# A change to a kernel

A Trainium2 kernel in Tile. Each change is traced through the code before it is run; then its result is given, and at the end why.

## The inputs

From the reference program:

~~~python
D_MODEL = 1024
BATCH = 1
SEQ = 256
DEPTH = 2
GRID_W = 64
CTX_LEN = 256
MIX_W = D_MODEL // 2
N_BRANCH = 4
CHUNK = 128
GMLP_GROUPS = 4
GMLP_GD = MIX_W // GMLP_GROUPS
CONV_W = 31
MLSTM_HEADS = 4
MLSTM_DH = MIX_W // MLSTM_HEADS
QK_CONV = 3
POOL_WINDOWS = (2, 4, 8, 16)
POOL_GD = MIX_W // len(POOL_WINDOWS)
D_FF = 128 * ((8 * D_MODEL // 3 + 127) // 128)
ALPHA = (2 * DEPTH) ** 0.25
BETA = (8 * DEPTH) ** -0.25
LN_EPS = 1e-6
FFN_RES = 0.5
OFF_A = 0
OFF_B = OFF_A + 2 * MIX_W
OFF_C = OFF_B + 2 * MIX_W
OFF_C_GATES = OFF_C + 3 * MIX_W
OFF_C_O = OFF_C_GATES + 4 * MLSTM_HEADS
OFF_D = OFF_C_O + MIX_W
OFF_G = OFF_D + MIX_W
IN_COLS = OFF_G + N_BRANCH * D_MODEL
kernel_name = "hybrid_gated_branch_dit_trunk"
~~~

The reference program's inputs, by name, type and shape:

~~~text
x: float32 [1, 256, 1024]
c: float32 [1, 1024]
ctx: float32 [1, 256, 1024]
c_ctx: float32 [1024]
w_ada: float32 [2, 1024, 9216]
b_ada: float32 [2, 9216]
ln_g: float32 [2, 3, 1024]
ln_b: float32 [2, 3, 1024]
ffn_w_in: float32 [2, 2, 1024, 5632]
ffn_w_out: float32 [2, 2, 2816, 1024]
w_in: float32 [2, 1024, 8720]
b_in: float32 [2, 8720]
gmlp_ln_g: float32 [2, 512]
gmlp_ln_b: float32 [2, 512]
gmlp_ws: float32 [2, 4, 128, 128]
gmlp_bs: float32 [2, 4, 128]
conv_w: float32 [2, 31, 512]
conv_b: float32 [2, 512]
conv_ln_g: float32 [2, 512]
conv_ln_b: float32 [2, 512]
qk_conv_w: float32 [2, 3, 1024]
mlstm_ln_g: float32 [2, 512]
pool_w: float32 [2, 4, 128, 128]
pool_scale: float32 [2, 512]
w_branch: float32 [2, 4, 512, 1024]
w_out: float32 [2, 1024, 1024]
~~~

## The kernel

This version passes the check below. Parts that the changes do not touch are left out, as marked.

~~~python
import math
from contextlib import ExitStack
import numpy as np
import concourse.bass as bass
import concourse.tile as tile
from concourse import mybir
from concourse._compat import with_exitstack
F32 = mybir.dt.float32
F32R = mybir.dt.float32r
AF = mybir.ActivationFunctionType
ALU = mybir.AluOpType
PSUM = bass.MemoryType.PSUM
D = 1024
T = 256
DEPTH = 2
DFF = 2816
NJ = DFF // 128
MW = 512
ALPHA = (2 * DEPTH) ** 0.25
EPS = 1e-6
WINS = (2, 4, 8, 16)
OFF_B = 1024
OFF_C = 2048
OFF_GT = 3584
OFF_O = 3600
OFF_D = 4112
OFF_G = 4624
PARTS = ((0, 6), (6, 14), (14, 22))
LAG = 4
AHEAD = 2
HEAD = 3
PUMPS = ((3, 3), (3, 0), (3, 1))
PLAIN = []
MID = (0, 1, 2)
_COLS = {}
# ... lines 36 to 42 left out
NCOL = _n
ORDER = ('B mD A V mA K O mB mC', 'B mD A V mA K O mB mC')
LEAD = ((-3, -19, -18, -14, -28, -19, -4, 28, 1), (0, -2, 0, 0, -5, 0, 0, 37, -4))
SLOW = (1.2, 1.05)
RR = (3, 2)
CHUNKS = {"A": ("Av", "Au"), "V": ("v",), "O": ("o",)}
MERGE = {"mA": 0, "mB": 1, "mC": 2, "mD": 3}
ROWS = ("bv", "bgv", "gg", "gb", "bs")
@with_exitstack
def trunk_kernel(ctx: ExitStack, tc: tile.TileContext, I: dict, out: bass.AP):
    nc = tc.nc
    const = ctx.enter_context(tc.tile_pool(name="const", bufs=1))
    wp = ctx.enter_context(tc.tile_pool(name="wp", bufs=3))
    xp = ctx.enter_context(tc.tile_pool(name="xp", bufs=8))
    bp = ctx.enter_context(tc.tile_pool(name="bp", bufs=33))
    sp = ctx.enter_context(tc.tile_pool(name="sp", bufs=4))
    psm = ctx.enter_context(tc.tile_pool(name="psm", bufs=5, space=PSUM))
    psx = ctx.enter_context(tc.tile_pool(name="psx", bufs=3, space=PSUM))
    uid = [0]
    def nm(s):
        uid[0] += 1
        return f"{s}{uid[0]}"
    def blk(s="b", dt=F32, w=512):
        return bp.tile([128, 520], dt, tag="b", name=nm(s))[:, :w]
    class Lower:
        def __init__(self, t):
            self.t = t
        def __getitem__(self, i):
            return self.t[i[0], i[1].start - T:i[1].stop - T]
    def blk2(s, cs, dt=F32):
        t = blk(s, dt)
        return (t, Lower(t)) if cs.start else (t, blk(s, dt))
    def mmb(s="mm"):
        return psm.tile([128, 512], F32, tag="mm", name=nm(s))
    def aux(s="ax"):
        return psx.tile([128, 512], F32, tag="ax", name=nm(s))
    def small(w, s="s"):
        return sp.tile([128, w], F32, tag=f"s{w}", name=nm(s))
    V, S, G_ = nc.vector, nc.scalar, nc.gpsimd
    work = {"pe": 0.0, "v": 0.0}
    def size(ap):
        return math.prod(ap.shape[1:])
    def counted(f, fix, per):
        def g(*a, **k):
            work["v"] += fix + per * size(k["out"] if "out" in k else a[0])
            return f(*a, **k)
        return g
    tt, stt = (counted(f, 70, 1.05) for f in (V.tensor_tensor, V.scalar_tensor_tensor))
    ts, scan = counted(V.tensor_scalar, 70, 0.55), counted(V.tensor_tensor_scan, 70, 1.05)
    def mm(o, w, x, **kw):
        n = size(o)
        work["pe"] += n * 1.69 if w.dtype == F32 else max(n * 0.42, 108 if n > 128 else 213)
        nc.tensor.matmul(o, w, x, **kw)
    def act(o, i, f, **kw):
        S.activation(o, i, f, **kw)
    def split(hi, lo, src, scale=None):
        if scale is None:
            act(hi, src, AF.Copy)
            tt(out=lo, in0=src, in1=hi.bitcast(F32), op=ALU.subtract)
        else:
            act(hi, src, AF.Copy, scale=scale)
            stt(out=lo, in0=src, scalar=scale, in1=hi.bitcast(F32), op0=ALU.mult, op1=ALU.subtract)
    def wload(ap, n=1024):
        raw = wp.tile([128, 1024], F32, tag="raw", name=nm("raw"), bufs=4)
        nc.sync.dma_start(raw[:, :n], ap)
        hi = wp.tile([128, 1024], F32R, tag="hi", name=nm("hi"), bufs=4)
        lo = wp.tile([128, 1024], F32R, tag="lo", name=nm("lo"), bufs=4)
        split(hi[:, :n], lo[:, :n], raw[:, :n])
        return hi, lo
    def mm3(ps, wh, wl, xh, xl, start, stop):
        mm(ps, wh, xh, start=start, stop=False)
        mm(ps, wh, xl, start=False, stop=False)
        mm(ps, wl, xh, start=False, stop=stop)
    ident = const.tile([128, 128], F32, name="ident")
    masks = const.tile([128, 2, 128], F32, name="masks")
    def sel(r):
        return ident[0:64, r:r + 1].to_broadcast([64, 128])
    identr = const.tile([128, 64], F32R, name="identr")
    def stack(o, c, src):
        act(o[0:64, c], src[0:64, c], AF.Copy)
        tt(out=o[64:128, c], in0=src[0:64, c], in1=o[0:64, c].bitcast(F32), op=ALU.subtract)
    def spread(o, r, x):
        mm(o, identr[:, r:r + 1].to_broadcast([128, 128]), x, start=True, stop=True)
    ones = {}
    for n in (512, 1024):
        ones[n] = const.tile([128, 128], F32, name=f"ones{n}")
        V.memset(ones[n], 1.0 / n)
    one_row = const.tile([64, T], F32, name="one_row")
    V.memset(one_row, 1.0)
    eps = const.tile([128, 1], F32, name="eps")
    V.memset(eps, EPS)
    cur = {}
    def load_c():
        c = sp.tile([128, 2080], F32, tag="big", name=nm("cbc"), bufs=1)[:, :2 * D]
        for v in range(2):
            q = slice(v * D, v * D + D)
            nc.sync.dma_start(c[:, q], I["cvec"][q].partition_broadcast(128))
            act(c[:, q], c[:, q], AF.Silu)
        cur["c"] = c.rearrange("p (v d) -> p v d", v=2)
        cur["junk"] = sp.tile([128, D], mybir.dt.bfloat16, tag="pd", name=nm("junk"), bufs=6)
    ccol = const.tile([128, 8, 2], F32, name="ccol")
    nc.sync.dma_start(ccol, I["ccol"])
    nc.sync.dma_start(ident, I["ident"])
    for r in (slice(0, 64), slice(64, 128)):
        act(identr[r], ident[r, r], AF.Copy)
    act(ccol, ccol, AF.Silu)
    load_c()
    cols = [const.tile([128, NCOL], F32, name=f"cols{l}") for l in range(DEPTH)]
    pos = const.tile([128, 272], F32, name="pos")
    def col(l, name, i=0, n=1):
        o = _COLS[name][0] + i
        return cols[l][:, o:o + n]
    ah = [const.tile([128, 512], F32, name=f"ah{k}") for k in range(8)]
    mod, gp, bpc, gate = {}, {}, {}, {}
    def mods(l, s):
        m = const.tile([128, 2, 24], F32, name=f"mod{l}{s}")
        mod[l, s] = m
        first = (l, s) == (0, 0)
        order = ([] if first else [c * 8 + k for k in range(8) for c in (1, 0)]) + [16 + k for k in range(8)]
        for n, t in enumerate(order):
            w = wp.tile([128, D], F32, tag="raw", name=nm("ada"), bufs=4)
# ... lines 164 to 166 left out
                                       op0=ALU.mult, op1=ALU.add, accum_out=m[:, v, t:t + 1])
                yield
            if n == 15 and not first:
                g = const.tile([128, 2, 8], F32, name=f"gp{l}{s}")
                b = const.tile([128, 2, 8], F32, name=f"bp{l}{s}")
                pl, pk = (l, s - 1) if s else (l - 1, 2)
                for v in range(2):
                    sc, sh = m[:, v, 8:16], m[:, v, 0:8]
                    tt(out=sh, in0=sh, in1=col(l, "b_ada", s * 24, 8), op=ALU.add)
                    tt(out=sc, in0=sc, in1=col(l, "b_ada", s * 24 + 8, 8), op=ALU.add)
                    stt(out=g[:, v], in0=sc, scalar=1.0, in1=col(pl, "ln_g", pk * 8, 8), op0=ALU.add, op1=ALU.mult)
                    stt(out=b[:, v], in0=sc, scalar=1.0, in1=col(pl, "ln_b", pk * 8, 8), op0=ALU.add, op1=ALU.mult)
                    tt(out=b[:, v], in0=b[:, v], in1=sh, op=ALU.add)
                gp[l, s], bpc[l, s] = g, b
        gt = const.tile([128, 2, 8], F32, name=f"gate{l}{s}")
        for v in range(2):
            tt(out=gt[:, v], in0=m[:, v, 16:24], in1=col(l, "b_ada", s * 24 + 16, 8), op=ALU.add)
        if s != 1:
            ts(out=gt, in0=gt, scalar1=0.5, scalar2=None, op0=ALU.mult)
        gate[l, s] = gt
    bg = []
    def pump(n):
        while n > 0 and bg:
            try:
                next(bg[0])
                n -= 1
            except StopIteration:
                bg.pop(0)
    def finish(g):
        for _ in g:
            pass
        if g in bg:
            bg.remove(g)
    def vcols(s):
        return slice(s * T, s * T + T)
    class Norm:
        def __init__(self, n, tiles, pre=False):
            self.n, self.tiles, self.pre, self.bc = n, tiles, pre, {}
        def arrive(self, m, cs):
            d = self.tiles[m]
            if m == 0:
                p = aux("sh")
                mm(p[:, cs], ones[self.n], d[:, cs], start=True, stop=True)
                self.sh = blk("sh")
                act(self.sh[:, cs], p[:, cs], AF.Copy, scale=self.n / 128.0)
            if m == 0 or not self.pre:
                tt(out=d[:, cs], in0=d[:, cs], in1=self.sh[:, cs], op=ALU.subtract)
            if m == 0 and self.pre:
                for t in self.tiles[1:]:
                    tt(out=t[:, cs], in0=t[:, cs], in1=self.sh[:, cs], op=ALU.subtract)
            sq = blk("sq")
            if m == len(self.tiles) - 1 and self.pre:
                tt(out=sq[:, cs], in0=d[:, cs], in1=d[:, cs], op=ALU.mult)
            else:
                act(sq[:, cs], d[:, cs], AF.Square)
            if m == len(self.tiles) - 2 and self.pre:
                act(sp.tile([128, 1], F32, tag="dmy", name=nm("dmy"), bufs=1), sq[:, cs.start:cs.start + 1], AF.Sqrt)
            if m == 0:
                self.q = sq
            else:
                if m == 1:
                    self.s = blk("lns")
                tt(out=self.q[:, cs], in0=self.q[:, cs], in1=sq[:, cs], op=ALU.add)
                tt(out=self.s[:, cs], in0=(self.tiles[0] if m == 1 else self.s)[:, cs], in1=d[:, cs], op=ALU.add)
        def finish(self, s):
            H = slice(0, 64)
            p = aux("st")
            for i, x in enumerate((self.q, self.s)):
                for q in range(2):
                    mm(p[32 * q:32 * q + 32, i * 128:i * 128 + 128], ones[self.n][:, 0:32],
                                     x[:, s * T + q * 128:s * T + q * 128 + 128], start=True, stop=True)
            e2, mu = p[H, 0:128], p[H, 128:256]
            m = sp.tile([64, 128], F32, tag="lnm", name=nm("lnm"), bufs=2)
            v = sp.tile([64, 128], F32, tag="lnv", name=nm("lnv"), bufs=2)
            b, c = aux("bcm"), aux("bcr")
            act(m, mu, AF.Copy)
            tt(out=v, in0=m, in1=m, op=ALU.mult)
            for q in range(2):
                mm(b[:, q * 128:q * 128 + 128], sel(32 * q), m, start=True, stop=True)
            tt(out=v, in0=e2, in1=v, op=ALU.subtract)
            act(v, v, AF.Sqrt, bias=eps[H])
            V.reciprocal(v, v)
            for q in range(2):
                mm(c[:, q * 128:q * 128 + 128], sel(32 * q), v, start=True, stop=True)
            self.bc[s] = b[:, 0:T], c[:, 0:T]
        def center(self, m, s, o):
            c = vcols(s)
            tt(out=o[:, c], in0=self.tiles[m][:, c], in1=self.bc[s][0], op=ALU.subtract)
        def scale(self, m, s, o):
            c = vcols(s)
            tt(out=o[:, c], in0=o[:, c], in1=self.bc[s][1], op=ALU.mult)
    def xtiles():
        return ([xp.tile([128, 512], F32R, tag="xh", name=nm("xh")) for _ in range(8)],
                [xp.tile([128, 512], F32R, tag="xl", name=nm("xl")) for _ in range(8)])
    def start(mid):
        xh, xl = xtiles()
        g = const.tile([128, 2, 8], F32, name="gp00")
        b = const.tile([128, 8, 2], F32, name="bp00")
        m = const.tile([128, 2, 8], F32, name="sc00")
        p = aux("shift")
        tiles, rows = [], None
        ws = {}
        def load(u):
            ws[u] = [blk("shw") for _ in range(4)]
            for i in range(4):
                nc.sync.dma_start(ws[u][i], I["wshift"][u, i])
        load(0)
        nc.sync.dma_start(cols[0], I["cols"][0])
        nc.sync.dma_start(pos, I["pos"])
        for u in range(4):
            wa = []
            for k in (2 * u, 2 * u + 1):
                wa.append(wp.tile([128, D], F32, tag="raw", name=nm("ada"), bufs=4))
                nc.sync.dma_start(wa[-1], I["wada"][0, 8 + k])
            for k in (2 * u, 2 * u + 1):
                nc.sync.dma_start(ah[k], I["xc"][k])
            if u < 3:
                load(u + 1)
            if u % 2 == 0:
                rows = aux("row")
            r = rows[0:2, (u % 2) * 256:(u % 2) * 256 + 256]
            for i in range(8):
                mm(r, ccol[:, i], ws[u][i // 2][:, (i % 2) * 256:(i % 2) * 256 + 256], start=i == 0, stop=i == 7)
            rs = blk("row")[0:2, 0:256]
            act(rs, r, AF.Copy)
            for k in (2 * u, 2 * u + 1):
                w = wa[k % 2]
                for v in range(2):
                    V.tensor_tensor_reduce(out=cur["junk"], in0=w, in1=cur["c"][:, v], scale=1.0, scalar=0.0,
                                           op0=ALU.mult, op1=ALU.add, accum_out=m[:, v, k:k + 1])
                ts(out=g[:, :, k], in0=m[:, :, k], scalar1=col(0, "b_ada", 8 + k), scalar2=1.0, op0=ALU.add, op1=ALU.add)
                mm(p[:, 2 * k:2 * k + 2], rs[:, (k % 2) * 128:(k % 2) * 128 + 128], ident[0:2, 0:2],
                                 start=True, stop=True)
                act(b[:, k], p[:, 2 * k:2 * k + 2], AF.Identity, bias=col(0, "b_ada", k))
                x3 = ah[k][:, T:].rearrange("p (r c) -> p r c", c=64)
                pk = (pos[:, 4 * k:4 * k + 4].rearrange("p (r c) -> p r c", c=1) if k < 4 else
                      pos[:, 16 + (k - 4) * 64:80 + (k - 4) * 64].rearrange("p (r c) -> p r c", r=1))
                G_.tensor_tensor(out=x3, in0=x3, in1=pk.to_broadcast([128, 4, 64]), op=ALU.add)
                xf = blk("xf")
                for v in range(2):
                    act(xf[:, vcols(v)], ah[k][:, vcols(v)], AF.Identity, scale=g[:, v, k:k + 1], bias=b[:, k, v:v + 1])
                split(xh[k], xl[k], xf)
            if u in MID:
# ... lines 310 to 312 left out
        for k in range(8):
            act(ah[k], ah[k], AF.Copy, scale=ALPHA)
        for l in range(DEPTH):
            for s in range(3):
                a = const.tile([128, 2, 8], F32, name=f"alg{l}{s}")
                ts(out=a[:, 0], in0=col(l, "ln_g", s * 8, 8), scalar1=ALPHA, scalar2=None, op0=ALU.mult)
                ts(out=a[:, 1], in0=col(l, "ln_b", s * 8, 8), scalar1=ALPHA, scalar2=None, op0=ALU.mult)
                alg[l, s] = a
        return xh, xl, tiles
    alg = {}
    class Boundary:
        def __init__(self, nrm, l, s, nl, ns_, keep, rest):
            self.nrm, self.ls, self.nx, self.keep, self.rest = nrm, (l, s), (nl, ns_), keep, rest
            self.xh, self.xl = xtiles()
            self.xf = {}
        def apply(self, v, ks):
            nrm = self.nrm
            c = vcols(v)
            for k in ks:
                z, xf = ah[k], blk("xf")
                if v:
                    self.xf[k] = xf
                nrm.scale(k, v, z)
                act(xf[:, c], z[:, c], AF.Identity, scale=gp[self.nx][:, v, k:k + 1], bias=bpc[self.nx][:, v, k:k + 1])
                split(self.xh[k][:, c], self.xl[k][:, c], xf[:, c])
        def carry(self, v):
            a = alg[self.ls]
            c = vcols(v)
            if v in self.keep:
                for k in range(8):
                    act(ah[k][:, c], ah[k][:, c], AF.Identity, scale=a[:, 0, k:k + 1], bias=a[:, 1, k:k + 1])
        def later(self, order):
            for v in order:
                if v not in self.keep:
                    for k in range(8):
                        self.nrm.center(k, v, ah[k])
                        self.apply(v, range(k, k + 1))
                        yield
        def prep(self, v):
            if v not in self.nrm.bc:
                self.nrm.finish(v)
                for k in range(HEAD):
                    self.nrm.center(k, v, ah[k])
                self.apply(v, range(HEAD))
                for k in range(HEAD, 8):
                    self.nrm.center(k, v, ah[k])
                for w, go in self.rest:
                    go()
                    self.nrm.finish(w)
                self.apply(v, range(HEAD, 8))
            else:
                for k in range(8):
                    self.nrm.center(k, v, ah[k])
                self.apply(v, range(8))
    def ktile(w, k):
        if isinstance(w, list):
            w, k = w[k // 4], k % 4
        return w[:, k * 128:k * 128 + 128]
    def mmk(tiles, xh, xl, c):
        n = len(xh)
        for k in range(n):
            for p, wh, wl in tiles:
                mm3(p[:, c], ktile(wh, k), ktile(wl, k), xh[k][:, c], xl[k][:, c], k == 0, k == n - 1)
    def head_tiles(tiles, bd, order, cs):
        for v in order:
            if cs.start <= v * T:
                bd.prep(v)
                mmk(tiles, bd.xh, bd.xl, vcols(v))
        for v in order:
            if cs.start <= v * T:
                bd.carry(v)
    def out_tiles(load, gh, gl, cs, order, evac, lag):
        n = len(gh)
        for m in range(8 - lag):
            wh, wl = load(m)
            p = mmb()
            mmk([(p, wh, wl)], gh, gl, cs)
            evac(m, p, cs, order)
        late = []
        for m in range(8 - lag, 8):
            wh, wl = load(m)
            late.append((m, mmb(), wh, wl))
        todo = []
        for i, v in enumerate(order if lag else ()):
            def go(v=v):
                for m, p, wh, wl in late:
                    mmk([(p, wh, wl)], gh, gl, vcols(v))
                    evac(m, p, vcols(v), (v,))
            if i:
                todo.append((v, go))
            else:
                go()
        return todo
    def resid(m, ps, l, s, sets):
        for v in sets:
            stt(out=ah[m][:, vcols(v)], in0=ps[:, vcols(v)], scalar=gate[l, s][:, v, m:m + 1],
                in1=ah[m][:, vcols(v)], op0=ALU.mult, op1=ALU.add)
    def ffn_tiles(l, w, js):
        tiles = []
        for j in js:
            for h in range(2):
                wh, wl = wload(I["ffn_in"][l, w, j, h])
                tiles.append((mmb(), wh, wl))
        return tiles
    def first_tiles(n):
        if n < 2:
            return ffn_tiles(0, 0, (n,))
        tiles = []
        for h in range(2):
            raw = wp.tile([128, D], F32, tag="raw", name=nm("raw"), bufs=4)
            nc.sync.dma_start(raw, I["ffn_in"][0, 0, n, h])
            hi, lo = [blk("wh", F32R) for _ in range(2)], [blk("wl", F32R) for _ in range(2)]
            for i in range(2):
                split(hi[i], lo[i], raw[:, i * 512:i * 512 + 512])
            tiles.append((aux() if h else mmb(), hi, lo))
        return tiles
    def ffn(l, w, bd, first, cs, order, np_, nm_=1):
        s = 2 * w
        nrm = Norm(1024, ah, True)
        xh, xl = first[:2] if bd is None else (bd.xh, bd.xl)
        rest = None
        for pi, (j0, j1) in enumerate(PARTS):
            gh, gl = [], []
            j = j0
            while j < j1:
                js = list(range(len(first[2]) // 2 if bd is None else 2)) if j == 0 else [j]
                tiles = first[2] if j == 0 and bd is None else ffn_tiles(l, w, js)
                if j == 0 and bd is not None:
                    head_tiles(tiles, bd, order, cs)
                elif j == 0:
                    mmk(tiles, xh, xl, cs)
                else:
                    for t in tiles:
                        mmk([t], xh, xl, cs)
                for i, jj in enumerate(js):
                    sg = blk("sg")
                    act(sg[:, cs], tiles[2 * i][0][:, cs], AF.Silu)
                    tt(out=sg[:, cs], in0=sg[:, cs], in1=tiles[2 * i + 1][0][:, cs], op=ALU.mult)
                    a, b = blk2("gh", cs, F32R)
                    split(a[:, cs], b[:, cs], sg[:, cs])
                    gh.append(a)
                    gl.append(b)
                    pump(np_)
                j += len(js)
            if pi == 0:
                finish_gate(l, s)
            fin = pi == len(PARTS) - 1
            def evac(m, p, c, vs):
                resid(m, p, l, s, vs)
                if fin:
                    nrm.arrive(m, c)
                pump(nm_)
            rest = out_tiles(lambda m: wload(I["ffn_out"][l, w, m, :, j0 * 128:j1 * 128], (j1 - j0) * 128),
                             gh, gl, cs, order, evac, LAG if fin and len(order) > 1 else 0)
        return nrm, rest
    mgen = {(l, s): mods(l, s) for l in range(DEPTH) for s in range(3)}
    def finish_gate(l, s):
        if (l, s) not in gate:
            finish(mgen[l, s])
    def mixer(l, bd, cs, sets, order):
# ... lines 473 to 475 left out
        def pump():
            while tasks and work["v"] * SLOW[l] < work["pe"] + lead[0]:
                turn[0] += 1
                t = tasks[turn[0] % min(len(tasks), RR[l])]
                try:
                    next(t[2])
                except StopIteration:
                    tasks.remove(t)
        def push(name, g):
            tasks.append((steps.index(name), len(tasks), g))
            tasks.sort(key=lambda t: t[:2])
        def finish(name):
            for t in [t for t in tasks if t[0] <= steps.index(name)]:
                for _ in t[2]:
                    pass
                tasks.remove(t)
        nset = len(sets)
        N = nset * T
        hasctx = 0 in sets
        order_x = [v for v in order if v in sets]
        every = slice(0, 512)
        steps = ORDER[l].split()
        plan = []
        for n in steps:
            if n in MERGE:
                i = MERGE[n]
                for m2 in range(4):
                    plan += [("br", i * 4 + m2), ("G", i * 8 + 2 * m2), ("G", i * 8 + 2 * m2 + 1)]
            elif n in CHUNKS:
                plan += [(g, h) for g in CHUNKS[n] for h in range(4)]
            else:
# ... lines 507 to 509 left out
        def chunk(key):
            n = plan.index(key)
            for x in plan[n:n + 1 + AHEAD]:
                if x not in ready:
                    w = I["w_" + x[0]][l]
                    w = w[x[1] // 4, x[1] % 4] if x[0] == "br" else w[x[1]]
                    if plain(x):
                        ready[x] = wp.tile([128, 1024], F32, tag="raw", name=nm("raw"), bufs=4)
# ... lines 518 to 522 left out
        def plain(key):
            return not hasctx and key in PLAIN
        def inproj(grp, i, c=cs):
            w = chunk((grp, i))
            p = mmb()
            if plain((grp, i)):
                for k in range(8):
                    mm(p[:, c], w[:, k * 128:k * 128 + 128], bd.xf[k][:, c], start=k == 0, stop=k == 7)
                return p
            wh, wl = w
            for k in range(8):
                q = slice(k * 128, k * 128 + 128)
                mm3(p[:, c], wh[:, q], wl[:, q], xh[k][:, c], xl[k][:, c], k == 0, k == 7)
            return p
        def tokproj(grp, toks):
            ps = {t: mmb() for t in toks}
            for i in range(4):
                wh, wl = chunk((grp, i))
                for t in toks:
                    for kk in range(2):
                        k = 2 * i + kk
                        q = slice(kk * 512, kk * 512 + 512)
                        c = slice(t * 128, t * 128 + 128)
                        st, sp_ = k == 0, k == 7
                        mm(ps[t], xh[k][:, c], wh[:, q], start=st, stop=False)
                        mm(ps[t], xl[k][:, c], wh[:, q], start=False, stop=False)
                        mm(ps[t], xh[k][:, c], wl[:, q], start=False, stop=sp_)
            return ps
        def v3(ap):
            return ap.rearrange("p (s t) -> p s t", t=T)
        def padded(w, s="pd"):
            if 2 * w <= 520:
                return blk(s, F32, 2 * w).rearrange("p (s t) -> p s t", t=w)
            t = sp.tile([128, 2, 286], F32, tag="pd", name=nm(s), bufs=6)
            return t[:, :, :w]
        def row(n):
            r = blk("row")
            nc.sync.dma_start(r, I["rows"][l, ROWS.index(n)].partition_broadcast(128))
            return r
        toks = list(range(4)) if hasctx else [2, 3]
        yd = {}
        def pool_in():
# ... lines 565 to 569 left out
            for g in range(4):
                wh, wl = wload(I["w_D"][l, g])
                tiles.append((mmb(), wh, wl))
            head_tiles(tiles, bd, order, cs)
            for g in (3, 2, 1, 0):
                w = WINS[g]
                lo = w // 2
                p = tiles[g][0]
                G_.memset(ph[g][:, :nset, 0:lo], 0.0)
                G_.memset(ph[g][:, :nset, lo + T:w + T], 0.0)
                act(ph[g][:, :nset, lo:lo + T], v3(p[:, cs]), AF.Identity, bias=col(l, "b_d", g))
            pw = blk("pw")
            nc.sync.dma_start(pw, I["pool_w"][l])
            pwh, pwl = blk("pwh", F32R), blk("pwl", F32R)
            split(pwh, pwl, pw)
            def run():
                for g in (3, 2, 1, 0):
                    w, lo = WINS[g], WINS[g] // 2
                    src = ph[g][:, :nset]
                    n, step = T + w, 1
                    tmp = [padded(T + w), padded(T + w)] if w > 2 else None
# ... lines 591 to 621 left out
        def conv_in():
            wv = sp.tile([128, 124], F32, tag="cw", name=nm("cw"), bufs=1)
            ts(out=wv, in0=col(l, "conv_w", 0, 124), scalar1=0.5, scalar2=None, op0=ALU.mult)
            hb = sp.tile([128, 4], F32, tag="chb", name=nm("chb"), bufs=1)
# ... lines 626 to 674 left out
        def gmlp_in():
# ... lines 676 to 692 left out
            def run():
                mv = sp.tile([128, 4, 2], F32, tag="gmv", name=nm("gmv"), bufs=1)
# ... lines 695 to 700 left out
                rs = sp.tile([128, 4], F32, tag="grs", name=nm("grs"), bufs=1)
# ... lines 702 to 724 left out
        KSC = (MW // 4) ** -0.5
        R = slice(0, 64)
        dirs = ((0, slice(0, 32)), (1, slice(32, 64)))
        X = {}
        kq = {}
        def b3(ap):
            return ap.rearrange("p (b t) -> p b t", t=128)
# ... lines 732 to 747 left out
        def gates_v_in():
            raw = wp.tile([128, 1024], F32, tag="raw", name=nm("raw"), bufs=4)
            nc.sync.dma_start(raw[:, :128], I["w_gt"][l])
            hi = wp.tile([128, 1024], F32R, tag="hi", name=nm("hi"), bufs=4)
            lo = wp.tile([128, 1024], F32R, tag="lo", name=nm("lo"), bufs=4)
# ... lines 753 to 766 left out
            vaug = sp.tile([128, 2080], F32, tag="big", name=nm("vaug"), bufs=1).rearrange("p (t h c) -> p t h c", t=4, h=4)
# ... lines 768 to 774 left out
        def rows_run():
            def view(t, r, s, d):
                x = t[r, s * T:s * T + T]
                return x if d == 0 else x[:, ::-1]
# ... lines 779 to 817 left out
            cb = sp.tile([128, 2, 4, 64], F32, tag="colb", name=nm("colb"), bufs=1)
# ... lines 819 to 822 left out
            wc = sp.tile([128, 2, 64], F32, tag="wcols", name=nm("wcols"), bufs=1)
# ... lines 824 to 827 left out
        def kq_in(h):
            conv3("k", h, every, inproj("k", h, every), col(l, "b_k", h))
            conv3("q", h, cs, inproj("q", h), col(l, "b_q", h))
            return head_run(h)
        def head_run(h):
# ... lines 833 to 845 left out
            for d in range(2):
                for st in range(2):
                    mm(pCv[:, d, :129], kwv[:, d, st], vaug[:, st, h, 0:129], start=st == 0, stop=st == 1)
            cst = blk("cst", w=260).rearrange("p (d c) -> p d c", c=130)
            act(cst[:, :, 0:129], pCv[:, :, 0:129], AF.Copy, scale=0.5 * KSC)
            yield
            cf = 0.25 * KSC
            for s in sets:
                o = s * T
                pq = aux("qk")
                for st in range(2):
                    mm(pq[:, st * T:st * T + T], k[:, o + st * 128:o + st * 128 + 128], q[:, o:o + T],
                                     start=True, stop=True)
                qk = blk("qk")
                act(qk, pq, AF.Copy, scale=cf)
                qkv = b3(qk)
                Sx = []
                qw = blk("qw") if s == 1 else None
                for d in range(2):
                    c = 32 * d + h
                    pB = aux("M")
                    spread(pB[:, :T], c, Ms[:, o:o + T])
                    rw = b3(pB[:, :T])
                    mk = blk("mk")
                    mkv = b3(mk[:, :T])
                    tt(out=mkv, in0=rw, in1=masks[:, d:d + 1].to_broadcast([128, 2, 128]), op=ALU.add)
                    Ev = b3(blk("E")[:, :384])
                    mid = (rw[:, 1], 0) if d == 0 else (rw[:, 0], 1)
                    for i, (src, st) in enumerate(((mkv[:, 0], 0), mid, (mkv[:, 1], 1))):
                        act(Ev[:, i], src, AF.Exp, scale=-1.0, bias=cb[:, 0, 2 * s + st, c:c + 1])
                    yield
                    if d == 0:
                        tt(out=Ev[:, 0:2], in0=Ev[:, 0:2], in1=qkv[:, 0:2], op=ALU.mult)
                        tt(out=Ev[:, 2], in0=Ev[:, 2], in1=qkv[:, 3], op=ALU.mult)
                    else:
                        tt(out=Ev[:, 0], in0=Ev[:, 0], in1=qkv[:, 0], op=ALU.mult)
                        tt(out=Ev[:, 1:3], in0=Ev[:, 1:3], in1=qkv[:, 2:4], op=ALU.mult)
                    Sx.append(Ev)
                    if s == 1:
                        pW = aux("w")
                        spread(pW[:, :T], c, ws[:, T:])
                        stt(out=qw[:, d * T:d * T + T], in0=q[:, T:], scalar=0.5, in1=pW[:, :T], op0=ALU.mult, op1=ALU.mult)
                    yield
                for ti in range(2):
                    t = 2 * s + ti
                    pn_ = aux("num")
                    pv = pn_[:, :260].rearrange("p (d c) -> p d c", c=130)
                    for d in range(2):
                        if d == 0:
                            terms = [(0, 0)] if ti == 0 else [(1, 0), (2, 1)]
                        else:
                            terms = [(0, 0), (1, 1)] if ti == 0 else [(2, 1)]
                        ops = [(Sx[d][:, bi], vaug[:, 2 * s + st, h, 0:129]) for bi, st in terms]
                        if s == 1:
                            ops.append((qw[:, d * T + ti * 128:d * T + ti * 128 + 128], cst[:, d, 0:129]))
                        for n, (x, y) in enumerate(ops):
                            mm(pv[:, d, 0:129], x, y, start=n == 0, stop=n == len(ops) - 1)
                    dn = small(2, "dn")
                    em = cb[:, 1, t].rearrange("p (d x) -> p d x", x=32)[:, :, h]
                    stt(out=dn, in0=pv[:, :, 128], scalar=-1.0, in1=em, op0=ALU.mult, op1=ALU.max)
                    tt(out=dn, in0=pv[:, :, 128], in1=dn, op=ALU.max)
                    V.reciprocal(dn, dn)
                    c = slice(h * 128, h * 128 + 128)
                    act(hs[t][:, c], pv[:, 0, 0:128], AF.Copy, scale=dn[:, 0:1])
                    stt(out=hs[t][:, c], in0=pv[:, 1, 0:128], scalar=dn[:, 1:2], in1=hs[t][:, c], op0=ALU.mult, op1=ALU.add)
                    yield
        og = []
        def o_in():
            ob = sp.tile([128, 4], F32, tag="ob", name=nm("ob"), bufs=1)
            ts(out=ob, in0=col(l, "b_o", 0, 4), scalar1=0.5, scalar2=None, op0=ALU.mult)
            for h in range(4):
                po = inproj("o", h)
                og.append(blk("og"))
                act(og[h][:, cs], po[:, cs], AF.Tanh, scale=0.5, bias=ob[:, h:h + 1])
                pump()
        def mlstm_out():
            hs = X["hs"]
            hg = sp.tile([128, 4], F32, tag="hg", name=nm("hg"), bufs=1)
            ts(out=hg, in0=col(l, "mlstm_g", 0, 4), scalar1=0.5, scalar2=None, op0=ALU.mult)
            for t in toks:
                mv = sp.tile([128, 4, 2], F32, tag="hmv", name=nm("hmv"), bufs=2)
                for h in range(4):
                    st = small(6, "hst")
                    V.bn_stats(st, hs[t][:, h * 128:h * 128 + 128])
                    V.bn_aggr(mv[:, h], st)
                rs = small(4, "hrs")
                ts(out=rs, in0=mv[:, :, 1], scalar1=EPS, scalar2=None, op0=ALU.add)
                act(rs, rs, AF.Sqrt)
                V.reciprocal(rs, rs)
                for h in range(4):
                    c = slice(h * 128, h * 128 + 128)
                    ts(out=hs[t][:, c], in0=hs[t][:, c], scalar1=mv[:, h, 0:1], scalar2=rs[:, h:h + 1],
                       op0=ALU.subtract, op1=ALU.mult)
            for h in range(4):
                p = aux("hT")
                c = slice(h * 128, h * 128 + 128)
                for t in toks:
                    nc.tensor.transpose(p[:, t * 128:t * 128 + 128], hs[t][:, c], ident)
                z = blk("yc")
                act(z[:, cs], p[:, cs], AF.Copy, scale=hg[:, h:h + 1])
                stt(out=z[:, cs], in0=og[h][:, cs], scalar=1.0, in1=z[:, cs], op0=ALU.add, op1=ALU.mult)
                yc.append(z)
        mg = []
        hbg = sp.tile([128, 32], F32, tag="hbg", name=nm("hbg"), bufs=1)
        ts(out=hbg, in0=col(l, "b_g", 0, 32), scalar1=0.5, scalar2=None, op0=ALU.mult)
        def merge(i, y, scale):
            first = not mg
            yh, yl = [], []
            for k in range(4):
                a, b = blk2("yh", cs, F32R)
                split(a[:, cs], b[:, cs], y[k][:, cs], scale)
                yh.append(a)
                yl.append(b)
            for m2 in range(4):
                bh, bl = chunk(("br", i * 4 + m2))
                for mm_ in range(2):
# ... lines 962 to 964 left out
                    for k in range(4):
                        c = slice(k * 256 + mm_ * 128, k * 256 + mm_ * 128 + 128)
                        mm3(pp[:, cs], bh[:, c], bl[:, c], yh[k][:, cs], yl[k][:, cs], k == 0, k == 3)
                    th = blk("th")
                    act(th[:, cs], pg[:, cs], AF.Tanh, scale=0.5, bias=hbg[:, i * 8 + m:i * 8 + m + 1])
                    if first:
                        if m % 2 == 0:
                            mg.extend(blk2("mg", cs))
                        stt(out=mg[m][:, cs], in0=th[:, cs], scalar=1.0, in1=pp[:, cs], op0=ALU.add, op1=ALU.mult)
                    else:
                        stt(out=th[:, cs], in0=th[:, cs], scalar=1.0, in1=pp[:, cs], op0=ALU.add, op1=ALU.mult)
                        tt(out=mg[m][:, cs], in0=mg[m][:, cs], in1=th[:, cs], op=ALU.add)
                    pump()
        push("mD", pool_in())
        for n, x in zip(steps, LEAD[l]):
            lead[0] = 1000 * x
            finish(n)
            if n == "B":
                push("mB", conv_in())
                if not hasctx:
                    push("V", bd.later(order))
            elif n == "A":
                push("mA", gmlp_in())
            elif n == "V":
                push("K", gates_v_in())
            elif n == "K":
                for h in range(4):
                    push("mC", kq_in(h))
                    pump()
            elif n == "O":
                o_in()
            else:
                if n == "mC":
                    mlstm_out()
                i = MERGE[n]
                merge(i, (ya, yb, yc, yd)[i], 0.5 if n == "mB" else None)
        gh, gl = [], []
        for k in range(8):
            a, b = blk2("mh", cs, F32R)
            split(a[:, cs], b[:, cs], mg[k][:, cs], 0.5)
            gh.append(a)
            gl.append(b)
        finish_gate(l, 1)
        nrm = Norm(1024, ah, True)
        def evac(m, p, c, vs):
            resid(m, p, l, 1, vs)
            nrm.arrive(m, c)
        rest = out_tiles(lambda m: chunk(("o2", m)), gh, gl, cs, order_x, evac, LAG if nset > 1 else 0)
        return nrm, rest
    full, xonly = slice(0, 512), slice(T, 512)
    order = (1, 0)
    x0 = start(first_tiles)
    bg += [mgen[0, 0], mgen[0, 1], mgen[0, 2]]
    nrm, rest = ffn(0, 0, None, x0, full, order, *PUMPS[0])
    finish(mgen[0, 1])
    finish(mgen[0, 2])
    bd = Boundary(nrm, 0, 0, 0, 1, (0, 1), rest)
    nrm, rest = mixer(0, bd, full, (0, 1), order)
    load_c()
    bd = Boundary(nrm, 0, 1, 0, 2, (0, 1), rest)
    bg += [mgen[1, 0], mgen[1, 1], mgen[1, 2]]
    nrm, rest = ffn(0, 1, bd, None, full, order, *PUMPS[1])
    finish(mgen[1, 0])
    bd = Boundary(nrm, 0, 2, 1, 0, (0, 1), rest)
    nrm, rest = ffn(1, 0, bd, None, full, order, *PUMPS[2])
    finish(mgen[1, 1])
    finish(mgen[1, 2])
    bd = Boundary(nrm, 1, 0, 1, 1, (1,), rest)
    nrm, rest = mixer(1, bd, xonly, (1,), order)
    bd = Boundary(nrm, 1, 1, 1, 2, (1,), rest)
    nrm, rest = ffn(1, 1, bd, None, xonly, (1,), 0, 0)
    nrm.finish(1)
    for k in range(8):
        nrm.center(k, 1, ah[k])
    for k in range(8):
        z, o = ah[k], blk("o")
        nrm.scale(k, 1, z)
        g, b = col(1, "ln_g", 16 + k), col(1, "ln_b", 16 + k)
        if k % 2:
            ts(out=o[:, xonly], in0=z[:, xonly], scalar1=g, scalar2=b, op0=ALU.mult, op1=ALU.add)
        else:
            act(o[:, xonly], z[:, xonly], AF.Identity, scale=g, bias=b)
        nc.sync.dma_start(out[k], o[:, xonly])
def _pos_table():
    q = D // 4
    t = np.arange(T)
    r = (t // 64).astype(np.float32)
    c = (t % 64).astype(np.float32)
    f = np.exp((-math.log(10000.0) * np.arange(q, dtype=np.float32) / np.float32(q)).astype(np.float32)).astype(np.float32)
    er, ec = (r[:, None] * f).astype(np.float32), (c[:, None] * f).astype(np.float32)
    p = np.concatenate([np.sin(er), np.cos(er), np.sin(ec), np.cos(ec)], axis=-1).astype(np.float32)
    p = p.T.reshape(8, 128, 4, 64)
    row, cl = p[:4, :, :, 0], p[4:, :, 0, :]
    return np.concatenate([row.transpose(1, 0, 2).reshape(128, 16), cl.transpose(1, 0, 2).reshape(128, 256)], axis=1)
def _kmaj(w):
    K, n = w.shape
    return w.reshape(K // 128, 128, n // 128, 128).transpose(2, 1, 0, 3).reshape(n // 128, 128, K)
def _layout(a):
    o = {}
    L = DEPTH
# ... lines 1065 to 1071 left out
    o["wshift"] = a["w_ada"][0, :, :D].reshape(4, 2, 128, 4, 256).transpose(3, 0, 2, 1, 4).reshape(4, 4, 128, 512)
    o["ident"] = np.eye(128, dtype=np.float32)
    i = np.arange(128)
    f = np.where(i[None, :] >= i[:, None], 0.0, 1e30)
# ... lines 1076 to 1078 left out
    for w in WINS:
        lo, hi = w // 2, w - 1 - w // 2
        inv.append(1.0 / (np.clip(t + hi + 1, 0, T) - np.clip(t - lo, 0, T)))
    o["invc"] = np.stack(inv).astype(np.float32).reshape(2, 512)
    o["wada"] = a["w_ada"].transpose(0, 2, 1).reshape(L, 72, 128, D)
# ... lines 1084 to 1087 left out
    def grp(c0, n):
        return np.stack([_kmaj(win[l, :, c0:c0 + n]) for l in range(L)])
    def mov(c0):
        return win[:, :, c0:c0 + 512].reshape(L, 4, 2, 128, 512).transpose(0, 1, 3, 2, 4).reshape(L, 4, 128, D)
# ... lines 1092 to 1110 left out
    def put(name, v):
        s, n = _COLS[name]
        cols[:, :, s:s + n] = v.reshape(L, n, 128).transpose(0, 2, 1)
# ... lines 1114 to 1133 left out
def kernel(**inputs):
    import concourse.bacc as _bacc
    from concourse.bass_utils import run_bass_kernel_spmd as _run
    arrays = _layout({k: np.asarray(v) for k, v in inputs.items()})
    nc = _bacc.Bacc("TRN2", target_bir_lowering=False, num_devices=1)
    feeds, aps = {}, {}
    for name, a in arrays.items():
        feeds[f"in_{name}"] = a
        aps[name] = nc.dram_tensor(f"in_{name}", a.shape, mybir.dt.from_np(a.dtype), kind="ExternalInput").ap()
    out = nc.dram_tensor("out_0_dram", (8, 128, T), F32, kind="ExternalOutput").ap()
# ... lines 1144 to 1149 left out
~~~

## The check

Each version is built for the chip and then run in the instruction-level simulator with its race detector on. The run must end, and the outputs must be finite and agree with the reference within bounds. A version can fail by a data race, a semaphore race, a deadlock, NaN or inf, wrong values, a read of memory that it has not written, or a refusal by the build. The simulator fills memory that was never written with NaN and refuses most reads of bytes that still belong to an earlier tile. Tile gives a tile its slot at its first write; tiles of one tag take their slots in the order in which the code first writes them, while other ready work may be reordered; a deadlock over slots is found when the kernel is built. The race detector takes semaphore waits and drains, with what follows from them, as order. Queue order serves between TensorE's matmuls and transposes, except in the row-tile case below; on another engine it does not order a compute instruction's write after an earlier compute instruction's read, whatever the distance. It also counts as data races, when nothing orders them, two engines on one PSUM bank and 32-partition quadrant, reads included; two matmuls from different row tiles of one tiling mode into one bank and quadrant; and two Pool instructions in which different Q7 cores both read or both write the same 16 partitions, the cores being counted from each operand's start partition. A wait on an engine's compute instruction covers its earlier compute instructions. Most reads of SBUF or PSUM bytes last written under another tensor's name are refused, padding included.

## Change 1, to the kernel above

~~~diff
--- before.py
+++ after.py
@@ -115,8 +115,6 @@
         mm(ps, wl, xh, start=False, stop=stop)
     ident = const.tile([128, 128], F32, name="ident")
     masks = const.tile([128, 2, 128], F32, name="masks")
-    def sel(r):
-        return ident[0:64, r:r + 1].to_broadcast([64, 128])
     identr = const.tile([128, 64], F32R, name="identr")
     def stack(o, c, src):
         act(o[0:64, c], src[0:64, c], AF.Copy)
@@ -222,32 +220,36 @@
             if m == len(self.tiles) - 2 and self.pre:
                 act(sp.tile([128, 1], F32, tag="dmy", name=nm("dmy"), bufs=1), sq[:, cs.start:cs.start + 1], AF.Sqrt)
             if m == 0:
-                self.q = sq
+                self.q, self.s = [sq], []
+            elif m == len(self.tiles) - 1 and self.pre and cs.start:
+                self.q.append(sq)
+                self.s.append(d)
             else:
                 if m == 1:
-                    self.s = blk("lns")
-                tt(out=self.q[:, cs], in0=self.q[:, cs], in1=sq[:, cs], op=ALU.add)
-                tt(out=self.s[:, cs], in0=(self.tiles[0] if m == 1 else self.s)[:, cs], in1=d[:, cs], op=ALU.add)
+                    self.s.append(blk("lns"))
+                a, b = self.q[0], self.s[0]
+                tt(out=a[:, cs], in0=a[:, cs], in1=sq[:, cs], op=ALU.add)
+                tt(out=b[:, cs], in0=(self.tiles[0] if m == 1 else b)[:, cs], in1=d[:, cs], op=ALU.add)
         def finish(self, s):
-            H = slice(0, 64)
-            p = aux("st")
-            for i, x in enumerate((self.q, self.s)):
-                for q in range(2):
-                    mm(p[32 * q:32 * q + 32, i * 128:i * 128 + 128], ones[self.n][:, 0:32],
-                                     x[:, s * T + q * 128:s * T + q * 128 + 128], start=True, stop=True)
-            e2, mu = p[H, 0:128], p[H, 128:256]
-            m = sp.tile([64, 128], F32, tag="lnm", name=nm("lnm"), bufs=2)
-            v = sp.tile([64, 128], F32, tag="lnv", name=nm("lnv"), bufs=2)
+            n, cs = self.n, vcols(s)
             b, c = aux("bcm"), aux("bcr")
-            act(m, mu, AF.Copy)
-            tt(out=v, in0=m, in1=m, op=ALU.mult)
-            for q in range(2):
-                mm(b[:, q * 128:q * 128 + 128], sel(32 * q), m, start=True, stop=True)
+            for i, x in enumerate(self.s):
+                mm(b[:, 0:T], ones[n], x[:, cs], start=i == 0, stop=i == len(self.s) - 1)
+            ops = [(j, x, t) for i in range(len(self.q)) for j, x in ((0, self.q[i]), (1, self.s[i])) for t in range(2)]
+            for i, (j, x, t) in enumerate(ops):
+                o, k = T + 4 * j + 2 * t, s * T + t * 128
+                mm(c[:, o:o + 2], x[:, k:k + 128], ones[n][:, 0:2], start=i == 0, stop=i == len(ops) - 1)
+            e2, mu = c[:, T:T + 4], c[:, T + 4:T + 8]
+            v = sp.tile([128, 4], F32, tag="lnv", name=nm("lnv"), bufs=2)
+            act(v, mu, AF.Square)
             tt(out=v, in0=e2, in1=v, op=ALU.subtract)
-            act(v, v, AF.Sqrt, bias=eps[H])
+            act(v, v, AF.Sqrt, bias=eps)
             V.reciprocal(v, v)
-            for q in range(2):
-                mm(c[:, q * 128:q * 128 + 128], sel(32 * q), v, start=True, stop=True)
+            dg = blk("dg")
+            for t in range(2):
+                ts(out=dg[:, t * 128:t * 128 + 128], in0=ident, scalar1=v[:, 2 * t:2 * t + 1], scalar2=float(n),
+                   op0=ALU.mult, op1=ALU.mult)
+            mm(c[:, 0:T], ones[n], dg[:, 0:T], start=True, stop=True)
             self.bc[s] = b[:, 0:T], c[:, 0:T]
         def center(self, m, s, o):
             c = vcols(s)
~~~

### Trace

1. The diff, in its order.
 - `sel(r)` is removed; it was a broadcast view of `ident[0:64]`.
 - In `Norm.arrive`, `self.q` and `self.s` become lists. At `m == 0` they are `[sq]` and `[]`. At the last m, with `pre` set and `cs.start` nonzero, `sq` and `d` are appended. Otherwise the running sums go into `self.q[0]` and `self.s[0]` (tag "b", 33 slots).
 - In `Norm.finish`, the 64-row statistics and tags "st" and "lnm" go. `b` gets a mean over the `self.s` list in columns 0:256. `c` gets the statistics in columns 256:264. Tag "lnv" becomes [128, 4], 2 slots. A new "dg" tile on tag "b" holds a diagonal, and `c[:, 0:T]` is written from it.

2. Does anything still call `sel`? The printed callers were the two loops in `finish`, and both are removed. `rows_run` and others are partly left out, so an unseen caller cannot be settled; the printed lines show none.

3. Are the shapes of the statistics matmuls legal? Stationary `x[:, k:k + 128]` is [128, 128], moving `ones[n][:, 0:2]` is [128, 2], and the output `c[:, o:o + 2]` is [128, 2] fp32 in PSUM. With s=1, t=1, k = 256+128 = 384 and the slice ends at 512. Offsets o are 256, 258, 260, 262, so e2 is 256:260 and mu is 260:264. Each output row is the sum over channels divided by n for one token. The shapes and the layout close.

4. Does a single start flag serve four column pairs? With one list entry, ops are q/t0, q/t1, s/t0, s/t1. Only i=0 has start=True. The Trainium skill's page "PSUM — Partial Sum Buffer" says such a first matmul clears the written bits of the whole bank over the quadrants it writes, and that a later one without the flag overwrites where the bit is clear. Columns 258, 260 and 262 therefore start by overwriting. A second list entry at i=4..7 finds the bits set and accumulates. The group stays in one bank on one engine, so nothing else resets it midway.

5. Is the rstd path right? `act(v, mu, AF.Square)` gives the squared mean, and `tt` takes e2 from PSUM and v from SBUF, so there is one PSUM tensor input. `eps` is [128, 1], matching v. `dg[:, t*128 : t*128+128]` is `ident * v[:, 2t] * n`, with one pointer scalar and one immediate. Both t write, so `dg[:, 0:256]` is complete before its read. Then `ones[n].T @ dg` gives (1/n)·n·rstd per column on all 128 partitions. Its start=True clears bits only, after e2 and mu were consumed, and the tile's dependencies order those reads. The algebra agrees with the old broadcast.

6. Does `center` or `scale` see the same view as before? `self.bc[s] = b[:, 0:T], c[:, 0:T]` keeps the same shape. The mean now comes straight from the sum over `self.s`, which needs each channel tile counted exactly once.

7. Which arrivals does the first FFN make? `ffn(0, 0, None, x0, full, (1, 0), ...)` uses `LAG` = 4 in its last part. m = 0..3 call `evac(m, p, cs, order)` with cs = 0:512.
 - m=0: `self.q = [sq0]`, `self.s = []`.
 - m=1: `self.s = [lns]`, with `lns = tiles[0] + d` on 0:512.
 - m=2, 3: both sums extended on 0:512.
 For m = 4..7, the first `go()` has v=1 and c = 256:512. m=4, 5, 6 extend `a` and `b` on 256:512.

8. The last tile for v=1: m=7, `self.pre` is True and `cs.start` is 256. A fresh `sq = blk("sq")` is made, and only `tt(out=sq[:, cs], in0=d[:, cs], in1=d[:, cs])` writes it, on 256:512. It is appended, so `self.q = [sq0, sq7]` and `self.s = [lns, ah[7]]`. The sum over both entries on 256:512 counts each m once, so `finish(1)` is correct.

9. What does v=0 do? `Boundary.prep(1)` runs `self.nrm.finish(1)`, three heads, then `for w, go in self.rest: go(); self.nrm.finish(w)` with w = 0. In that `go`, m = 4..7 arrive with c = 0:256, where `cs.start` is 0. At m=7 the middle branch is false, so the else branch adds the new `sq` and `d` into `self.q[0]` and `self.s[0]` on 0:256. The lists are not reset, since that happens only at `m == 0`; they still hold two entries.

10. `finish(0)` then walks both entries. For the mean, `for i, x in enumerate(self.s)` multiplies `lns[:, 0:256]` and `ah[7][:, 0:256]`. `lns` already contains ah[7] there, so channel block 7 counts twice.

11. Who wrote `self.q[1][:, 0:256]` before the statistics matmuls read it? ops for entry 1 with s=0 use k = 0 and 128, so `x[:, 0:128]` and `x[:, 128:256]` of sq7. Its sole writer in step 8 covers 256:512. The v=0 `sq` is another `blk` tile under another name. Those 256 columns hold either the never-written NaN fill or bytes of an earlier "b" tile in the reused slot. Neither is that tile's data, so the simulator refuses the read.

12. Is this reached? `mixer(0, bd, full, (0, 1), order)` calls `pool_in`, whose printed `head_tiles(tiles, bd, order, cs)` has v=1 first and `0 <= 256`, so `prep(1)` runs with `rest = [(0, go)]`. The path does not depend on the schedule.

13. Other sites: the xonly sites, `mixer(1, ...)` and the last `ffn`, have cs.start = 256 for every m and finish only set 1, so their two entries are consistent. The fault belongs to the two-set norms.

14. Weighing: PSUM flags, shapes, engines and the diagonal close. The double count of step 10 would give wrong values, but it is silent. The read of step 11 is certain in the first two-set norm and stops the run. The forecast is a refused read of memory never written under that tile's name.

Verdict before the run: it reads memory that it has not written, or goes out of bounds (chance of passing: 3 in 100).

### Result

The version read memory that it had not written, or went out of bounds.

~~~text
RuntimeError: Attempt to read data for sbuf tensor sq467_2915 (id: 438) accessed memory that's potentially conflicting with
  - sg333_2064 (line 66, id: 324)
~~~

## Trying a fix

Step 11 found this fault. The refused tensor `sq467_2915` is a separate last square, written on 256:512 only; `finish(0)` reads its 0:256. `sg333_2064`, allocated at line 66 in `blk`, last owned those bytes. The repair must also remove step 10's double count.

~~~diff
--- before.py
+++ after.py
@@ -233,8 +233,9 @@
         def finish(self, s):
             n, cs = self.n, vcols(s)
+            qs, ss = (self.q, self.s) if s else (self.q[:1], self.s[:1])
             b, c = aux("bcm"), aux("bcr")
-            for i, x in enumerate(self.s):
-                mm(b[:, 0:T], ones[n], x[:, cs], start=i == 0, stop=i == len(self.s) - 1)
-            ops = [(j, x, t) for i in range(len(self.q)) for j, x in ((0, self.q[i]), (1, self.s[i])) for t in range(2)]
+            for i, x in enumerate(ss):
+                mm(b[:, 0:T], ones[n], x[:, cs], start=i == 0, stop=i == len(ss) - 1)
+            ops = [(j, x, t) for i in range(len(qs)) for j, x in ((0, qs[i]), (1, ss[i])) for t in range(2)]
             for i, (j, x, t) in enumerate(ops):
                 o, k = T + 4 * j + 2 * t, s * T + t * 128
~~~

Set 0 folds its last tile into the first entries, so those alone are complete and count each channel block once. Set 1 keeps both entries, as the change intended. The patch adds no tile, and the short list still opens and closes each matmul group. The remaining risk is a second fault in the new statistics path, or in left-out uses of `Norm`, that the refused read hid. Chance of passing: 88 in 100.

The patched version passed the check.

The run confirms that set 0 can be finished from its first entries alone, and that the new statistics path builds, runs and agrees with the reference; the patched version was not run on a chip. The patch cures the fault: the unwritten half is no longer read and tile 7 enters set 0's sums once. It adds no order and gives up no part of the change; set 1 keeps its separate last entry. The printed lines show no other place to mend.

## Why change 1 failed

The rule that decides the case stands in the stated check: most reads of bytes that still belong to an earlier tile are refused, and the one by this statistics matmul is among them. Before the change `self.q` and `self.s` were one tile each. Tiles m = 0..3 had written both halves, and every later arrival only added into its own half, so either set could be finished from the same tile.

By the code a chip would be harmed (not run): leftover "sg" values would enter set 0's mean square, and tile 7, already summed in `self.s[0]`, would enter its mean twice.

The trace in hindsight. The forecast was right. Steps 9 and 11 decided it: the lists survive into set 0, and the appended tile's only writer covers 256:512. The result settles the either-or of step 11: the bytes belonged to an earlier tile, not to never-written fill. Step 11 drew a refusal from both cases.

A slip in step 1: `tags "st" and "lnm" go`. "st" is only a name given to `aux`, whose tag is "ax"; that tag stays in use, and "lnm" alone disappears. The recount of steps 4, 7, 8 and 10 holds: eight ops with two entries, m = 4..7 split by set, tile 7 counted twice in the mean. The patched version lacks that double count too. Step 12 rests on a printed call inside the partly left-out `pool_in`. Step 2 left unseen callers of `sel` open; the patched version also lacks `sel` and passed, which settles them.

To carry over. When a running sum becomes a list of partial tiles, check for each column range that is later finished that every entry was written there and was not already summed, above all where the append depends on which set arrives.
